# A change to a kernel

A Trainium2 kernel in Tile for eight cores. Each change is traced through the code before it is run; then its result is given, and at the end why.

## The inputs

From the reference program:

~~~python
D_MODEL = 2048
BATCH = 1
SEQ = 256
DEPTH = 2
CHUNK = 64
N_EVEN = (DEPTH + 1) // 2
N_ODD = DEPTH // 2
POOL_WIDTH = D_MODEL // 2
POOL_WINDOWS = (2, 4, 8, 16)
POOL_GROUP = POOL_WIDTH // len(POOL_WINDOWS)
GLA_HEADS = 4
GLA_DV = (D_MODEL // 2) // GLA_HEADS
GLA_DK = GLA_DV // 2
GLA_GATE_RANK = 16
GLA_TAU = 16.0
OFF_Q = POOL_WIDTH
OFF_K = OFF_Q + GLA_HEADS * GLA_DK
OFF_V = OFF_K + GLA_HEADS * GLA_DK
OFF_R = OFF_V + GLA_HEADS * GLA_DV
OFF_LR = OFF_R + GLA_HEADS * GLA_DV
P_AB = OFF_LR + GLA_GATE_RANK
MIX_AB = POOL_WIDTH + GLA_HEADS * GLA_DV
ATT_HEADS = 16
ATT_HEAD_DIM = D_MODEL // ATT_HEADS
ATT_PAST_CHUNKS = 8
REL_CLIP = 256
FFN_DIM = 5504
CONV_WIDTH = 3
ALPHA = (2.0 * DEPTH) ** 0.25
BETA = (8.0 * DEPTH) ** -0.25
LN_EPS = 1e-5
kernel_name = "hybrid_pool_gla_chunkattn_deepnorm_adaln"
_drawn_inputs = setup_float32
def setup_float32(seed: int = 0) -> dict:
    key = jax.random.key(0)
    ks = jax.random.split(key, 20)
    D = D_MODEL
    def nrm(k, shape, scale):
        return jax.random.normal(k, shape, jnp.float32) * scale
    return {
        "x": nrm(ks[0], (BATCH, SEQ, D), 1.0),
        "c": nrm(ks[1], (BATCH, D), 1.0),
        "w_ada": nrm(ks[2], (DEPTH, D, 6 * D), 0.2 * D ** -0.5),
        "b_ada": nrm(ks[3], (DEPTH, 6 * D), 0.01),
        "ln_g": 1.0 + nrm(ks[4], (DEPTH, 2, D), 0.02),
        "ln_b": nrm(ks[5], (DEPTH, 2, D), 0.02),
        "w_in_ab": nrm(ks[6], (N_EVEN, D, P_AB), D ** -0.5),
        "w_gate_lr": nrm(ks[7], (N_EVEN, GLA_GATE_RANK, GLA_HEADS * GLA_DK), GLA_GATE_RANK ** -0.5),
        "b_gate": nrm(ks[8], (N_EVEN, GLA_HEADS * GLA_DK), 0.1),
        "gla_norm_g": 1.0 + nrm(ks[9], (N_EVEN, GLA_HEADS * GLA_DV), 0.02),
        "w_pool": nrm(ks[10], (N_EVEN, len(POOL_WINDOWS), POOL_GROUP, POOL_GROUP), POOL_GROUP ** -0.5),
        "pool_scale": 1.0 + nrm(ks[11], (N_EVEN, POOL_WIDTH), 0.02),
        "w_out_ab": nrm(ks[12], (N_EVEN, MIX_AB, D), BETA * MIX_AB ** -0.5),
        "w_qkv": nrm(ks[13], (N_ODD, D, 3 * D), D ** -0.5),
        "rel_bias": nrm(ks[14], (N_ODD, ATT_HEADS, 2 * REL_CLIP + 1), 0.5),
        "w_o": nrm(ks[15], (N_ODD, D, D), BETA * D ** -0.5),
        "w_up": nrm(ks[16], (DEPTH, D, 2 * FFN_DIM), D ** -0.5),
        "conv_w": nrm(ks[17], (DEPTH, CONV_WIDTH, FFN_DIM), CONV_WIDTH ** -0.5),
        "conv_b": nrm(ks[18], (DEPTH, FFN_DIM), 0.02),
        "w_down": nrm(ks[19], (DEPTH, FFN_DIM, D), BETA * FFN_DIM ** -0.5),
    }
def setup_float32(seed=0):
    import zlib
    import numpy as np
    out = dict(_drawn_inputs(seed))
    spreads = {}
    factors = {'b_ada': 5.477,
     'w_gate_lr': 3.425,
     'b_gate': 8.0,
     'gla_norm_g': 8.0,
     'pool_scale': 8.0,
     'conv_b': 8.0}
    for name, (base, spread) in spreads.items():
        noise = np.random.default_rng([zlib.crc32(name.encode()), seed]).standard_normal(out[name].shape)
        drawn = base * np.exp(spread * noise) if base else spread * noise
        out[name] = __import__('jax').numpy.asarray(drawn.astype(out[name].dtype))
    for name, factor in factors.items():
        out[name] = (out[name] * factor).astype(out[name].dtype)
    return out
def setup_inputs():
    return {k: jnp.asarray(v).astype(jnp.bfloat16) for k, v in setup_float32(0).items()}
~~~

## The kernel

This version passes the check below.

~~~python
import numpy as np
import ml_dtypes
from concourse import mybir
import concourse.bass as bass
F32 = mybir.dt.float32
BF = mybir.dt.bfloat16
I32 = mybir.dt.int32
AF = mybir.ActivationFunctionType
OP = mybir.AluOpType
AX = mybir.AxisListType
ET = mybir.EngineType
CORES = ("core_a", "core_b", "hbm")
GROUPS = [list(range(8))]
ALPHA = 4.0 ** 0.25
EPS = 1e-5
NT = 16
T = 128
OWN = 16
WINDOWS = (2, 4, 8, 16)
def input_shard_spec():
    return {
        "c": (None, CORES),
        "w_ada": (None, CORES, None),
        "w_down": (None, CORES, None),
        "conv_w": (None, None, CORES),
        "conv_b": (None, CORES),
        "w_o": (None, CORES, None),
        "rel_bias": (None, CORES, None),
    }
def _tables():
    ident = np.eye(128, dtype=np.float32)
    anti = ident[::-1].copy()
    j = np.arange(128)[:, None]
    i = np.arange(128)[None, :]
    gmask = ((j // 64 == i // 64) & (j <= i)).astype(np.float32)
    base = np.concatenate([ident, anti, gmask], axis=1)
    pools = []
    cnts = []
    for w in WINDOWS:
        s_src = np.arange(256)[:, None]
        s_dst = np.arange(256)[None, :]
        cnt = np.minimum(np.arange(1, 257), w).astype(np.float32)
        m = ((s_src <= s_dst) & (s_src > s_dst - w)).astype(np.float32)
        m = m - (s_src == s_dst) * cnt[None, :]
        pools.append(np.concatenate([m[:128, :128], m[:128, 128:], m[128:, 128:]], axis=1))
        cnts.append((1.0 / cnt)[None, :])
    return base.astype(ml_dtypes.bfloat16), np.stack(pools).astype(ml_dtypes.bfloat16), np.stack(cnts).astype(np.float32)
def kernel(tc, ins, outs):
    nc = tc.nc
    base_np, pool_np, cnt_np = _tables()
    base_d = nc.inline_tensor(base_np, name="tbl_base")
    pool_d = nc.inline_tensor(pool_np, name="tbl_pool")
    cnt_d = nc.inline_tensor(cnt_np, name="tbl_cnt")
    pid = nc.partition_id()
    out = outs[0]
    from contextlib import ExitStack
    with ExitStack() as es:
        W = es.enter_context(tc.sbuf_pool(name="wts", bufs=1))
        WA = es.enter_context(tc.sbuf_pool(name="wada", bufs=12))
        C = es.enter_context(tc.sbuf_pool(name="consts", bufs=1))
        A = es.enter_context(tc.sbuf_pool(name="acts", bufs=2))
        PM = es.enter_context(tc.psum_pool(name="pmm", bufs=3))
        PA = es.enter_context(tc.psum_pool(name="paux", bufs=2))
        PL = es.enter_context(tc.psum_pool(name="pln", bufs=2))
        PD = es.enter_context(tc.psum_pool(name="pada", bufs=1))
        base = C.tile([128, 384], BF, name="base")
        pmat = C.tile([128, 384], BF, name="pmat")
        icnt = C.tile([128, 256], F32, name="icnt")
        ccol = C.tile([128, 2], BF, name="ccol")
        early = W.tile([128, 3, 4096], BF, name="early", tag="wd")
        xnat = early[:, 0, :].rearrange("p (g d) -> p g d", g=2)
        xT = early[:, 1, :].rearrange("p (t k) -> p t k", t=16)
        u0 = early[:, 2, :].rearrange("p (t k) -> p t k", t=16)
        vst = [C.tile([128, 128], BF, name="vst%d" % i) for i in range(5)]
        wg = C.tile([16, 128], BF, name="wg")
        wpool = C.tile([128, 2, 128], BF, name="wpool")
        bT = C.tile([128, 2, 2, 128], BF, name="bT")
        ident = base[:, 0:128]
        anti = base[:, 128:256]
        gmask = base[:, 256:384]
        yr_ = [C.tile([128, 8, 256], BF, name="yr%d" % g) for g in range(2)]
        ug_ = [C.tile([128, 8, 256], BF, name="ug%d" % g) for g in range(2)]
        ae_ = [C.tile([128, 8, n], F32, name="ae%d" % i) for i, n in enumerate((48, 48, 32))]
        cc = es.enter_context(tc.collective(replica_groups=GROUPS, shared_outs=[x_[:] for x_ in yr_ + ug_ + ae_], sems=23))
        es.enter_context(tc.manual_schedule(engines={ET.PE, ET.DVE, ET.Activation, ET.Pool, ET.SP}))
        nsem = [0]
        def xchg(dst, src, **kw):
            sem = cc.sems[nsem[0]]
            nsem[0] += 1
            inc = cc.remote_dma_broadcast_einops(dst, src, remote_sem=sem, **kw)
            cc.wait_inc(sem, inc, acquire=[dst])
        q2 = nc.scalar
        q2.dma_start(out=ccol[:], in_=ins["c"].rearrange("o (p k) -> p (o k)", k=2))
        q2.dma_start(out=base[:], in_=base_d[:, :])
        q2.dma_start(out=vst[1][0:96, :], in_=ins["b_ada"][0].rearrange("(r f) -> r f", f=128))
        q2.dma_start(out=vst[4][0:1, :], in_=ins["gla_norm_g"][0:1, bass.ds(pid * 128, 128)])
        q2.dma_start(out=vst[4][1:2, :], in_=ins["pool_scale"][0:1, bass.ds(pid * 128, 128)])
        q2.dma_start(out=vst[4][2:3, :], in_=ins["b_gate"][0:1, bass.ds((pid // 2) * 128, 128)])
        q1 = nc.sync
        small = [
            lambda: q1.dma_start(out=wg[:], in_=ins["w_gate_lr"][0][:, bass.ds((pid // 2) * 128, 128)]),
            lambda: q1.dma_start(out=pmat[:], in_=pool_d[:, :, :].rearrange("w a b -> (w a) b")[bass.ds((pid // 2) * 128, 128), :]),
            lambda: q1.dma_start(out=icnt[:], in_=cnt_d[:, :, :].rearrange("w o s -> (w o) s")[bass.ds(pid // 2, 1), :].broadcast_to([128, 256])),
            lambda: q1.dma_start(out=wpool[:], in_=ins["w_pool"][0].rearrange("g (k c) d -> c (g k) d", c=128)[:, bass.ds((pid // 2) * 2, 2), bass.ds((pid % 2) * 128, 128)]),
        ]
        def late_loads():
            q = nc.gpsimd
            q.dma_start(out=vst[0][0:64, :], in_=ins["ln_g"].rearrange("l i (t f) -> (l i t) f", f=128))
            q.dma_start(out=vst[0][64:128, :], in_=ins["ln_b"].rearrange("l i (t f) -> (l i t) f", f=128))
            q.dma_start(out=vst[2][0:96, :], in_=ins["b_ada"][1].rearrange("(r f) -> r f", f=128))
            q.dma_start(out=vst[3][0:24, 0:112], in_=ins["conv_w"][:, :, 0:448].rearrange("l i (r f) -> (l i) r f", f=112))
            q.dma_start(out=vst[3][24:36, 0:120], in_=ins["conv_w"][:, :, 448:688].rearrange("l i (r f) -> (l i) r f", f=120))
            q.dma_start(out=vst[3][36:44, 0:112], in_=ins["conv_b"][:, 0:448].rearrange("l (r f) -> l r f", f=112))
            q.dma_start(out=vst[3][44:48, 0:120], in_=ins["conv_b"][:, 448:688].rearrange("l (r f) -> l r f", f=120))
            for h in range(2):
                for k in range(2):
                    a = ins["rel_bias"][0, h, 129 + 128 * k:129 + 128 * k + 128]
                    ap = bass.AP(tensor=a.tensor, offset=a.offset, ap=[[1, 128], [1, 128]])
                    q.dma_start(out=bT[:, h, k, :], in_=ap)
        hist = []
        def wload(out_, in_, us, lim=3.3):
            i = nc.sync.dma_start(out=out_, in_=in_)
            tot = us
            for j in range(len(hist) - 1, -1, -1):
                tot += hist[j][1]
                if tot > lim:
                    tc.add_manual_dep(i.ins, hist[j][0].ins.name, mybir.DependencyInfo(mybir.DependencyClass.Sync, mybir.DependencyReason.DATA), reason="pace")
                    break
            hist.append((i, us))
        wq = nc.sync
        wada = ins["w_ada"]
        w_in = ins["w_in_ab"][0].rearrange("(k p) n -> p k n", p=128)
        wi = W.tile([128, 16, 912], BF, name="wi", tag="mixa")
        wo_ = W.tile([128, 2, 2048], BF, name="wo_", tag="mixb")
        def load_win():
            p2 = pid // 2
            cols = [
                (896, None, 16),
                (768, p2 * 128 + 1536, 128),
                (640, p2 * 128 + 1024, 128),
                (512, pid * 128 + 3072, 128),
                (0, p2 * 256 + 2048, 256),
                (256, p2 * 256, 256),
            ]
            for dst, off, n in cols:
                for k0 in ((0, 8) if n > 16 else (0,)):
                    kn = 8 if n > 16 else 16
                    s = w_in[:, k0:k0 + kn, bass.ds(off, n)] if off is not None else w_in[:, k0:k0 + kn, 4096:4112]
                    wload(wi[:, k0:k0 + kn, dst:dst + n], s, 1.5 if n > 16 else 0.9, 4.6)
                    if small:
                        small.pop(0)()
        def load_wout():
            w = ins["w_out_ab"][0]
            for k in range(2):
                for h in range(2):
                    wload(wo_[:, k, h * 1024:(h + 1) * 1024], w[bass.ds(pid * 128 + k * 1024, 128), h * 1024:(h + 1) * 1024], 0.8)
        JC = ((0, 336), (336, 352))
        JT = ((0, 112), (112, 112), (224, 112), (336, 112), (448, 120), (568, 120))
        def load_up(l):
            wu = ins["w_up"][l].rearrange("(k p) n -> p k n", p=128)
            ts = []
            for ci, (c0, cn) in enumerate(JC):
                g_ = W.tile([128, 16, cn], BF, name="wug%d%d" % (l, ci), tag="wug%d" % ci)
                a_ = W.tile([128, 16, cn], BF, name="wua%d%d" % (l, ci), tag="wua%d" % ci)
                for t_, off in ((g_, 5504 + c0), (a_, c0)):
                    for k0 in (0, 4, 8, 12):
                        wload(t_[:, k0:k0 + 4, :], wu[:, k0:k0 + 4, bass.ds(pid * 688 + off, cn)], 1.05)
                ts.append((g_, a_))
            return ts
        def load_down(l):
            wd = W.tile([128, 6, 2048], BF, name="wd%d" % l, tag="wd")
            w = ins["w_down"][l]
            for q in range(4):
                cs = slice(q * 512, (q + 1) * 512)
                for j in (0, 2):
                    wload(wd[0:112, j:j + 2, cs], w[j * 112:(j + 2) * 112, cs].rearrange("(j p) f -> p j f", p=112), 0.73)
                wload(wd[0:120, 4:6, cs], w[448:688, cs].rearrange("(j p) f -> p j f", p=120), 0.78)
            return wd
        wqk = W.tile([128, 16, 768], BF, name="wqk", tag="mixa")
        wo2 = W.tile([128, 2, 2048], BF, name="wo2", tag="mixb")
        def load_qkv():
            w = ins["w_qkv"][0].rearrange("(k p) n -> p k n", p=128)
            for i in (1, 0, 2):
                for k0 in (0, 4, 8, 12):
                    wload(wqk[:, k0:k0 + 4, i * 256:(i + 1) * 256], w[:, k0:k0 + 4, bass.ds(pid * 256 + i * 2048, 256)], 0.8)
            for k in range(2):
                for h in range(2):
                    wload(wo2[:, k, h * 1024:(h + 1) * 1024], ins["w_o"][0][k * 128:(k + 1) * 128, h * 1024:(h + 1) * 1024], 0.8)
        ones = C.tile([128, 128], F32, name="ones")
        nc.vector.memset(ones[:], 1.0 / 2048.0)
        one1 = C.tile([128, 1], F32, name="one1")
        nc.vector.memset(one1[:], 1.0)
        epst = C.tile([128, 1], F32, name="epst")
        nc.vector.memset(epst[:], EPS)
        cmask = C.tile([128, 256], F32, name="cmask")
        nc.vector.memset(cmask[:], 1.0)
        for i in range(4):
            nc.vector.memset(cmask[:, 64 * i:64 * i + 1], 0.0)
        ce = C.tile([128, 2], F32, name="ce")
        nc.scalar.activation(ce[:], ccol[:], AF.Tanh, scale=0.5)
        nc.vector.tensor_scalar(ce[:], ce[:], 0.5, 0.5, op0=OP.mult, op1=OP.add)
        cond = C.tile([128, 2], BF, name="cond")
        nc.vector.tensor_tensor(cond[:], ccol[:], ce[:], OP.mult)
        modT = [C.tile([128, 96], F32, name="mod%d" % l) for l in range(2)]
        vT = [C.tile([128, 128], F32, name="vT%d" % i) for i in range(5)]
        vA_ = C.tile([128, 128], F32, name="vTalpha")
        pd_all = PD.tile([128, 448], F32, name="adaps", tag="ada")
        ada_ps = pd_all[:, 0:192].rearrange("p (l c) -> p l c", l=2)
        ada_w = {}
        def warm(n):
            for _ in range(n):
                nc.tensor.matmul(pd_all[:, 192:448], ident, base[:, 0:256], start=True, stop=True)
        def vec_t(i, rows, cols=128):
            ps = PA.tile([128, 128], BF, name="vtp", tag="aux")
            nc.tensor.transpose(ps[0:cols, 0:rows], vst[i][0:rows, 0:cols], ident[0:rows, 0:rows])
            if i in (1, 4):
                nc.vector.tensor_copy(vT[i][0:cols, 0:rows], ps[0:cols, 0:rows])
            else:
                nc.scalar.copy(vT[i][0:cols, 0:rows], ps[0:cols, 0:rows])
        def ada_load(l, v):
            for h in range(4):
                t = WA.tile([128, 2, 512], BF, name="wa")
                c0 = v * 2048 + h * 512
                wload(t[:], wada[l].rearrange("(p k) f -> p k f", k=2)[:, :, c0:c0 + 512], 0.8)
                ada_w[(l, v, h)] = t
        def ada_mm(l, v):
            for h in range(4):
                wt = ada_w.pop((l, v, h))
                for t in range(4):
                    c = v * 16 + h * 4 + t
                    for k in range(2):
                        nc.tensor.matmul(ada_ps[:, l, c:c + 1], wt[:, k, t * 128:(t + 1) * 128], cond[:, k:k + 1], start=(k == 0), stop=(k == 1))
        ngath = [0]
        def ada_gather(*parts):
            i = ngath[0]
            ngath[0] += 1
            every = ae_[i % 3]
            n = sum(v1 - v0 for _, v0, v1 in parts) * 16
            mine = A.tile([128, n], F32, name="am%d" % i, tag="am", bufs=1)
            o = 0
            for l, v0, v1 in parts:
                w = (v1 - v0) * 16
                nc.scalar.copy(mine[:, o:o + w], ada_ps[:, l, v0 * 16:v1 * 16])
                o += w
            xchg(every[:, :, 0:n], mine[:], repeat="R p f -> S p R f")
            def finish():
                o = 0
                for l, v0, v1 in parts:
                    w = (v1 - v0) * 16
                    m = modT[l][:, v0 * 16:v1 * 16]
                    nc.vector.tensor_reduce(m, every[:, :, o:o + w].rearrange("p r c -> p c r"), axis=AX.X, op=OP.add)
                    nc.vector.tensor_tensor(m, m, vT[1 + l][:, v0 * 16:v1 * 16], OP.add)
                    o += w
            return finish
        def mod(l, v):
            return modT[l][:, v * 16:(v + 1) * 16]
        def lng(l, i, tab=None):
            tab = vT[0] if tab is None else tab
            return tab[:, (l * 2 + i) * 16:(l * 2 + i + 1) * 16]
        def lnb(l, i, tab=None):
            tab = vT[0] if tab is None else tab
            return tab[:, 64 + (l * 2 + i) * 16:64 + (l * 2 + i + 1) * 16]
        def cvw(l, i, j, m):
            if i < 3:
                r = (l * 3 + i) * 4 + j if j < 4 else 24 + (l * 3 + i) * 2 + j - 4
            else:
                r = 36 + l * 4 + j if j < 4 else 44 + l * 2 + j - 4
            return vT[3][0:m, r:r + 1]
        gng = C.tile([128, 1], F32, name="gng")[:]
        psc = vT[4][:, 1:2]
        bgt = vT[4][:, 2:3]
        coef = {}
        def make_coef(l, i):
            if (l, i) == (1, 1):
                return
            ml, s_, c_ = (l, 3, 4) if i == 0 else (l + 1, 0, 1)
            sp = C.tile([128, 16], F32, name="sp%d%d" % (l, i))
            nc.vector.tensor_scalar(sp[:], mod(ml, c_), 1.0, None, op0=OP.add)
            ca = C.tile([128, 16], F32, name="ca%d%d" % (l, i))
            cb = C.tile([128, 16], F32, name="cb%d%d" % (l, i))
            nc.vector.tensor_tensor(ca[:], lng(l, i), sp[:], OP.mult)
            nc.vector.tensor_tensor(cb[:], lnb(l, i), sp[:], OP.mult)
            nc.vector.tensor_tensor(cb[:], cb[:], mod(ml, s_), OP.add)
            coef[(l, i)] = (ca, cb)
        gates = {}
        def make_gate(l, i):
            gp = C.tile([128, 16], F32, name="gp%d%d" % (l, i))
            nc.vector.tensor_scalar(gp[:], mod(l, 2 if i == 0 else 5), 1.0, None, op0=OP.add)
            gates[(l, i)] = gp
        def bc(ap):
            return ap.unsqueeze(2).broadcast_to([128, 16, OWN])
        def bck(ap):
            return ap.unsqueeze(1).broadcast_to([128, 16, OWN])
        def quad(lhs, rhs_list, yp, tq, on_act=False):
            ps = PM.tile([128, 4, 128], F32, name="pj", tag="mm")
            for i in range(4):
                t = tq * 4 + i
                for k, r in enumerate(rhs_list):
                    nc.tensor.matmul(ps[:, i, :], lhs(k, t), r, start=(k == 0), stop=(k == len(rhs_list) - 1))
            o = yp[:, :, tq * 4:tq * 4 + 4, :].rearrange("p s t k -> p t s k")
            i_ = ps[:].rearrange("p t (s k) -> p t s k", s=8)
            if tq % 2 == 0 and not on_act:
                nc.vector.tensor_copy(o, i_)
            else:
                nc.scalar.copy(o, i_)
        def new_yp():
            return A.tile([128, 8, 16, OWN], BF, name="yp", tag="yp")
        def send(g, yp, t0=0, t1=16):
            xchg(yr_[g][:, :, t0 * OWN:t1 * OWN], yp[:, :, t0:t1, :].rearrange("p s t k -> p s (t k)"), rearrange="R p S f -> S p R f")
        def project(lhs, rhs_list, g, hook=None):
            yp = new_yp()
            for tq in range(4):
                quad(lhs, rhs_list, yp, tq, hook is not None)
                if hook is not None:
                    hook(tq)
            send(g, yp)
        xres = [None, None]
        u_of = [None, None]
        FINE = "fine"
        def rsqrt_steps(y, rs, tn, between=None):
            nc.vector.tensor_scalar(y.bitcast(I32), rs.bitcast(I32), -0.5, 1597466888.0, op0=OP.mult, op1=OP.add)
            yield
            for it, c in enumerate((1.5008789, 1.5000006)):
                nc.vector.tensor_tensor(tn, y, y, OP.mult)
                if it == 0 and between is not None:
                    between()
                yield
                nc.vector.scalar_tensor_tensor(tn, tn, -0.5, rs, op0=OP.mult, op1=OP.mult)
                yield
                nc.vector.scalar_tensor_tensor(y, tn, c, y, op0=OP.add, op1=OP.mult)
                yield
        def rsqrt(*a):
            for _ in rsqrt_steps(*a):
                pass
        def ln(l, i, g, nh=1):
            yr = yr_[g]
            ys = PL.tile([128, 16, OWN], F32, name="ys", tag="ln")
            gp = gates[(l, i)]
            v = A.tile([128, 16, OWN], F32, name="v", tag="v", bufs=2)
            sq = A.tile([128, 16, OWN], F32, name="sq", tag="sq", bufs=1)
            st = A.tile([128, nh, 2, OWN], F32, name="st", tag="st%d" % nh, bufs=2)
            w = 16 // nh
            for h in range(nh):
                ts = slice(h * w, (h + 1) * w)
                for r in range(8):
                    nc.tensor.matmul(ys[:, ts, :].rearrange("p t k -> p (t k)"), ident, yr[:, r, h * w * OWN:(h + 1) * w * OWN], start=(r == 0), stop=(r == 7))
                nc.vector.tensor_tensor(v[:, ts, :], ys[:, ts, :], gp[:, ts].unsqueeze(2).broadcast_to([128, w, OWN]), OP.mult)
                nc.vector.tensor_tensor(v[:, ts, :], v[:, ts, :], xres[g][:, ts, :], OP.add)
                nc.scalar.activation(sq[:, ts, :], v[:, ts, :], AF.Square)
                nc.vector.tensor_reduce(st[:, h, 0, :], v[:, ts, :].rearrange("p t k -> p k t"), axis=AX.X, op=OP.add)
                nc.vector.tensor_reduce(st[:, h, 1, :], sq[:, ts, :].rearrange("p t k -> p k t"), axis=AX.X, op=OP.add)
                yield
            mp = PL.tile([128, 2, OWN], F32, name="mp", tag="ln")
            for h in range(nh):
                nc.tensor.matmul(mp[:].rearrange("p a k -> p (a k)"), ones[:], st[:, h, :, :].rearrange("p a k -> p (a k)"), start=(h == 0), stop=(h == nh - 1))
            mm = A.tile([128, 2, OWN], F32, name="mm", tag="mmv")
            nc.vector.tensor_copy(mm[:], mp[:])
            rs = A.tile([128, OWN], F32, name="rs", tag="rs")
            nc.vector.scalar_tensor_tensor(rs[:], mm[:, 0, :], -1.0, mm[:, 0, :], op0=OP.mult, op1=OP.mult)
            yield FINE
            xm = A.tile([128, 16, OWN], F32, name="xm", tag="xm", bufs=2)
            nc.vector.tensor_tensor(xm[:], v[:], bck(mm[:, 0, :]), OP.subtract)
            nc.vector.tensor_tensor(rs[:], mm[:, 1, :], rs[:], OP.add)
            yield FINE
            nc.vector.tensor_scalar(rs[:], rs[:], 0.0, EPS, op0=OP.max, op1=OP.add)
            yield FINE
            y = A.tile([128, OWN], F32, name="y", tag="y")
            tn = A.tile([128, OWN], F32, name="tn", tag="tn")
            last = (l, i) == (1, 1)
            ca, cb = (lng(l, i), lnb(l, i)) if last else (coef[(l, i)][0][:], coef[(l, i)][1][:])
            tmp = A.tile([128, 16, OWN], F32, name="tmpu", tag="tmpu", bufs=1)
            for _ in rsqrt_steps(y[:], rs[:], tn[:], lambda: nc.vector.tensor_tensor(tmp[:], xm[:], bc(ca), OP.mult)):
                yield FINE
            nc.vector.tensor_tensor(tmp[:], tmp[:], bck(y[:]), OP.mult)
            if not last:
                us = A.tile([128, 16, OWN], BF, name="us", tag="us", bufs=2)
                nc.vector.tensor_tensor(us[:], tmp[:], bc(cb), OP.add)
                ug = ug_[g]
                xchg(ug[:], us[:].rearrange("p t k -> p (t k)"), repeat="R p f -> S p R f")
                u_of[g] = lambda t: ug[:, :, t * OWN:(t + 1) * OWN]
                yield
                xr = A.tile([128, 16, OWN], F32, name="xr%d" % g, tag="xr%d" % g, bufs=1)
                nc.vector.tensor_tensor(xm[:], xm[:], bck(y[:]), OP.mult)
                nc.vector.tensor_tensor(xr[:], xm[:], bc(lng(l, i, vA_)), OP.mult)
                nc.vector.tensor_tensor(xr[:], xr[:], bc(lnb(l, i, vA_)), OP.add)
                xres[g] = xr
                return
            xf = A.tile([128, 2, OWN, 8], BF, name="xf", tag="us", bufs=2)
            for h in range(2):
                nc.vector.tensor_tensor(xf[:, h, :, :].rearrange("p k q -> p q k"), tmp[:].rearrange("p (q h) k -> p h q k", h=2)[:, h], cb.rearrange("p (q h) -> p h q", h=2)[:, h].unsqueeze(2).broadcast_to([128, 8, OWN]), OP.add)
            yield
            fo = PA.tile([128, 2, 128], BF, name="fo", tag="aux")
            for h in range(2):
                nc.tensor.transpose(fo[:, h, :], xf[:, h, :, :].rearrange("p k q -> p (k q)"), ident)
            xo = A.tile([128, 2, 128], BF, name="xo", tag="vn")
            nc.vector.tensor_copy(xo[:], fo[:])
            xe = ug_[g]
            xchg(xe[:], xo[:].rearrange("p h f -> p (h f)"), repeat="R p f -> S p R f")
            oa = out[0, g * 128:g * 128 + 128, :]
            o_ap = bass.AP(tensor=oa.tensor, offset=oa.offset, ap=[[256, 128], [16 * 2048, 8], [1, 256]])
            nc.sync.dma_start(out=o_ap, in_=xe[:])
        def go(gen, n=1):
            for _ in range(n):
                while next(gen, None) is FINE:
                    pass
        def weave(*gens):
            live = list(gens)
            while live:
                for g_ in list(live):
                    if next(g_, None) is not FINE:
                        live.remove(g_)
        DK = 128 ** -0.5
        def mixer0(u0, hookB):
            def u(k, g=None):
                return u0[:, k, :] if g is None else u0[:, k, g * 128:(g + 1) * 128]
            lp = PA.tile([16, 256], F32, name="lp", tag="aux")
            for k in range(16):
                nc.tensor.matmul(lp[:], wi[:, k, 896:912], u(k), start=(k == 0), stop=(k == 15))
            lrT = A.tile([16, 256], BF, name="lrT", tag="lrT", bufs=1)
            nc.vector.tensor_copy(lrT[:], lp[:])
            kq = PM.tile([128, 2, 256], F32, name="kq", tag="mm")
            gps = PA.tile([128, 256], F32, name="gps", tag="aux")
            for i, c0 in ((0, 768), (1, 640)):
                for k in range(16):
                    nc.tensor.matmul(kq[:, i, :], wi[:, k, c0:c0 + 128], u(k), start=(k == 0), stop=(k == 15))
                if i == 0:
                    nc.tensor.matmul(gps[:], wg[:], lrT[:], start=True, stop=True)
            vec_t(4, 3)
            nc.vector.tensor_scalar(gng, vT[4][:, 0:1], 0.5, None, op0=OP.mult)
            ab = A.tile([128, 256], F32, name="ab", tag="sq", bufs=1)
            nc.scalar.activation(ab[:], gps[:], AF.Abs, bias=bgt)
            nc.scalar.activation(ab[:], ab[:], AF.Exp, scale=-1.0)
            nc.scalar.activation(ab[:], ab[:], AF.Ln, bias=one1[:])
            la = A.tile([128, 256], F32, name="la", tag="tmpu", bufs=1)
            nc.vector.tensor_scalar(la[:], gps[:], bgt, 0.0, op0=OP.add, op1=OP.min)
            nc.vector.tensor_tensor(la[:], la[:], ab[:], OP.subtract)
            bcum = A.tile([128, 256], F32, name="bcum", tag="v", bufs=2)
            nc.vector.tensor_tensor_scan(bcum[:], cmask[:], la[:], 0.0, op0=OP.mult, op1=OP.add)
            eb = A.tile([128, 256], F32, name="eb", tag="eb", bufs=1)
            enb = A.tile([128, 256], F32, name="enb", tag="xm", bufs=2)
            nc.scalar.activation(eb[:], bcum[:], AF.Exp, scale=1.0 / 16.0)
            nc.scalar.activation(enb[:], bcum[:], AF.Exp, scale=-1.0 / 16.0)
            pr = PM.tile([128, 256], F32, name="pr", tag="mm")
            for k in range(16):
                nc.tensor.matmul(pr[:], wi[:, k, 512:640], u(k), start=(k == 0), stop=(k == 15))
            qd = A.tile([128, 256], BF, name="qd", tag="qd", bufs=1)
            nc.vector.scalar_tensor_tensor(qd[:], kq[:, 1, :], DK, eb[:], op0=OP.mult, op1=OP.mult)
            kf = A.tile([128, 256], F32, name="kf", tag="xm", bufs=2)
            nc.vector.tensor_tensor(kf[:], kq[:, 0, :], enb[:], OP.mult)
            kb = A.tile([128, 256], BF, name="kb", tag="kb", bufs=1)
            nc.scalar.copy(kb[:], kf[:])
            kd = A.tile([128, 256], BF, name="kd", tag="kd", bufs=1)
            nc.vector.tensor_tensor(kd[:].rearrange("p (c t) -> p c t", t=64), kf[:].rearrange("p (c t) -> p c t", t=64), eb[:].rearrange("p (c t) -> p c t", t=64)[:, :, 63:64].broadcast_to([128, 4, 64]), OP.mult)
            th = A.tile([128, 256], F32, name="th", tag="sq", bufs=1)
            nc.scalar.activation(th[:], pr[:], AF.Tanh, scale=0.5)
            vn = []
            for g in range(2):
                pv = PM.tile([128, 256], F32, name="pv%d" % g, tag="mm")
                for k in range(16):
                    nc.tensor.matmul(pv[:], u(k, g), wi[:, k, 0:256], start=(k == 0), stop=(k == 15))
                t_ = A.tile([128, 256], BF, name="vn%d" % g, tag="vn")
                if g == 0:
                    nc.vector.tensor_copy(t_[:], pv[:])
                else:
                    nc.scalar.copy(t_[:], pv[:])
                vn.append(t_)
            ktp = PA.tile([128, 2, 128], BF, name="ktp", tag="aux")
            sp = PA.tile([128, 2, 128], F32, name="sp", tag="aux")
            for g in range(2):
                nc.tensor.transpose(ktp[:, g, :], kd[:, g * 128:(g + 1) * 128], ident)
            for g in range(2):
                nc.tensor.matmul(sp[:, g, :], kb[:, g * 128:(g + 1) * 128], qd[:, g * 128:(g + 1) * 128], start=True, stop=True)
            kdn = A.tile([128, 2, 128], BF, name="kdn", tag="kdn", bufs=1)
            nc.scalar.copy(kdn[:], ktp[:])
            sm = A.tile([128, 2, 128], BF, name="sm", tag="sm", bufs=1)
            nc.vector.tensor_tensor(sm[:], sp[:], gmask.unsqueeze(1).broadcast_to([128, 2, 128]), OP.mult)
            rc = A.tile([128, 256], F32, name="rc", tag="tmpu", bufs=1)
            nc.vector.scalar_tensor_tensor(rc[:], th[:], 1.0, pr[:], op0=OP.add, op1=OP.mult)
            pn = []
            nbs = [None]
            nfs = []
            pps = [PM.tile([128, 256], F32, name="pp%d" % g, tag="mm") for g in range(2)]
            def pool_mm(g, k0, k1):
                for k in range(k0, k1):
                    nc.tensor.matmul(pps[g][:], u(k, g), wi[:, k, 256:512], start=(k == 0), stop=(k == 15))
                if k1 == 16:
                    t_ = A.tile([128, 256], BF, name="pn%d" % g, tag="pn")
                    nc.scalar.copy(t_[:], pps[g][:])
                    pn.append(t_)
            def chunk_state(c):
                up = PA.tile([128, 256], F32, name="up", tag="aux")
                r0 = (c % 2) * 64
                nc.tensor.matmul(up[:], kdn[r0:r0 + 64, c // 2, :], vn[c // 2][r0:r0 + 64, :], start=True, stop=True)
                nf = A.tile([128, 256], F32, name="nf", tag="nf")
                if c == 0:
                    nc.vector.tensor_copy(nf[:], up[:])
                else:
                    nc.vector.scalar_tensor_tensor(nf[:], nfs[-1][:], eb[:, c * 64 + 63:c * 64 + 64], up[:], op0=OP.mult, op1=OP.add)
                nb = A.tile([128, 256], BF, name="nb", tag="nb", bufs=3)
                nc.scalar.copy(nb[:], nf[:])
                nbs.append(nb)
                nfs.append(nf)
            pool_mm(0, 0, 4)
            chunk_state(0)
            chunk_state(1)
            pool_mm(0, 4, 16)
            chunk_state(2)
            pool_mm(1, 0, 10)
            op_ = PL.tile([128, 2, 256], F32, name="op_", tag="ln")
            for ci in range(4):
                g, c = ci // 2, ci % 2
                oc = op_[c * 64:(c + 1) * 64, g, :]
                nc.tensor.matmul(oc, sm[:, g, c * 64:(c + 1) * 64], vn[g][:], start=True, stop=(ci == 0))
                if ci > 0:
                    nc.tensor.matmul(oc, qd[:, ci * 64:(ci + 1) * 64], nbs[ci][:], start=False, stop=True)
            pool_mm(1, 10, 16)
            vec_t(0, 128)
            vec_t(2, 96)
            vec_t(3, 48, 120)
            dp = PA.tile([128, 2, 256], F32, name="dp", tag="aux")
            for f in range(2):
                fs = slice(f * 128, (f + 1) * 128)
                nc.tensor.matmul(dp[:, f, 0:128], pn[0][:, fs], pmat[:, 0:128], start=True, stop=True)
                nc.tensor.matmul(dp[:, f, 128:256], pn[0][:, fs], pmat[:, 128:256], start=True, stop=False)
                nc.tensor.matmul(dp[:, f, 128:256], pn[1][:, fs], pmat[:, 256:384], start=False, stop=True)
            ada_mm(0, 2)
            fin02 = ada_gather((0, 2, 3))
            warm(14)
            ba = A.tile([128, 2, 2], F32, name="ba", tag="ba", bufs=1)
            for g in range(2):
                bs = A.tile([128, 6], F32, name="bs", tag="bs")
                nc.vector.bn_stats(bs[:], op_[:, g, :])
                nc.vector.bn_aggr(ba[:, g, :], bs[:])
            dd = A.tile([128, 2, 256], BF, name="dd", tag="dd", bufs=1)
            rs = A.tile([128, 3, 2], F32, name="rs0", tag="rs0", bufs=1)
            nc.vector.tensor_scalar(rs[:, 0, :], ba[:, :, 1], EPS, None, op0=OP.add)
            rsqrt(rs[:, 1, :], rs[:, 0, :], rs[:, 2, :], lambda: nc.vector.tensor_tensor(dd[:], dp[:], icnt[:].unsqueeze(1).broadcast_to([128, 2, 256]), OP.mult))
            yap = PA.tile([128, 256], F32, name="yap", tag="aux")
            for f in range(2):
                nc.tensor.matmul(yap[:], wpool[:, f, :], dd[:, f, :], start=(f == 0), stop=(f == 1))
            warm(5)
            ya = A.tile([128, 256], BF, name="ya", tag="ya", bufs=1)
            nc.scalar.activation(ya[:], yap[:], AF.Copy, scale=psc)
            on = A.tile([128, 2, 128], BF, name="on", tag="on", bufs=1)
            otp = PA.tile([128, 2, 128], BF, name="otp", tag="aux")
            yb = A.tile([128, 256], BF, name="yb", tag="yb", bufs=1)
            for g in range(2):
                nc.vector.tensor_scalar(on[:, g, :], op_[:, g, bass.ds((pid % 2) * 128, 128)], ba[:, g, 0:1], rs[:, 1, g:g + 1], op0=OP.subtract, op1=OP.mult)
            for g in range(2):
                gs = slice(g * 128, (g + 1) * 128)
                nc.tensor.transpose(otp[:, g, :], on[:, g, :], ident)
            for g in range(2):
                gs = slice(g * 128, (g + 1) * 128)
                nc.vector.scalar_tensor_tensor(yb[:, gs], otp[:, g, :], gng, rc[:, gs], op0=OP.mult, op1=OP.mult)
            warm(2)
            for g in range(2):
                gs = slice(g * 128, (g + 1) * 128)
                project(lambda k, t: wo_[:, k, t * 128:(t + 1) * 128], [ya[:, gs], yb[:, gs]], g, hookB if g == 1 else None)
                if g == 0:
                    fin02()
                    make_gate(0, 0)
        kT = [C.tile([128, 256], BF, name="kT%d" % h) for h in range(2)]
        vA = C.tile([128, 2, 256], BF, name="vA")
        def mixer1(g, fill=lambda: None):
            u = u_of[g]
            pq = PM.tile([128, 4, 128], F32, name="pq", tag="mm")
            for i, c0 in enumerate((256, 384, 0, 128)):
                for k in range(16):
                    nc.tensor.matmul(pq[:, i, :], wqk[:, k, c0:c0 + 128], u(k), start=(k == 0), stop=(k == 15))
                if i == 1:
                    yield
            for h in range(2):
                nc.vector.tensor_copy(kT[h][:, g * 128:(g + 1) * 128], pq[:, h, :])
            qT = A.tile([128, 2, 128], BF, name="qT", tag="qT")
            nc.scalar.activation(qT[:], pq[:, 2:4, :], AF.Copy, scale=DK)
            yield
            pv = PM.tile([128, 2, 128], F32, name="pv", tag="mm")
            for i in range(2):
                for k in range(16):
                    nc.tensor.matmul(pv[:, i, :], wqk[:, k, 512 + i * 128:640 + i * 128], u(k), start=(k == 0), stop=(k == 15))
            vt = A.tile([128, 2, 128], BF, name="vt", tag="vt")
            nc.vector.tensor_copy(vt[:], pv[:])
            yield
            nk = (g + 1) * 128
            oT = A.tile([128, 2, 128], BF, name="oT", tag="oT")
            ss = []
            for h in range(2):
                s_ = PA.tile([128, 256], F32, name="s_", tag="aux")
                for b in range(g + 1):
                    nc.tensor.matmul(s_[:, b * 128:(b + 1) * 128], qT[:, h, :], kT[h][:, b * 128:(b + 1) * 128], start=True, stop=False)
                    nc.tensor.matmul(s_[:, b * 128:(b + 1) * 128], bT[:, h, g - b, :], anti, start=False, stop=True)
                ss.append(s_)
            pvt = PL.tile([128, 2, 128], BF, name="pvt", tag="ln")
            for i in range(2):
                nc.tensor.transpose(pvt[:, i, :], vt[:, i, :], ident)
            fill()
            yield FINE
            pbs = []
            for h in range(2):
                s_ = ss[h]
                mx = A.tile([128, 1], F32, name="mx", tag="mx")
                nc.vector.tensor_reduce(mx[:], s_[:, 0:nk], axis=AX.X, op=OP.max, negate=True)
                p_ = A.tile([128, 256], F32, name="p_", tag="nf")
                sm_ = A.tile([128, 1], F32, name="sm_", tag="sm_")
                nc.scalar.activation(p_[:, 0:nk], s_[:, 0:nk], AF.Exp, bias=mx[:], accum_out=sm_[:])
                pbs.append((p_, sm_))
                yield FINE
            nc.scalar.copy(vA[:, g, :], pvt[:].rearrange("p a b -> p (a b)"))
            pTs = []
            for h in range(2):
                p_, sm_ = pbs[h]
                nc.vector.reciprocal(sm_[:], sm_[:])
                yield FINE
                pb = A.tile([128, 256], BF, name="pb", tag="pb")
                nc.vector.tensor_scalar(pb[:, 0:nk], p_[:, 0:nk], sm_[:], None, op0=OP.mult)
                pTs.append(pb)
                yield FINE
            for h in range(2):
                pt = PA.tile([128, 2, 128], BF, name="pt", tag="aux")
                for b in range(g + 1):
                    nc.tensor.transpose(pt[:, b, :], pTs[h][:, b * 128:(b + 1) * 128], ident)
                pT = A.tile([128, 2, 128], BF, name="pT", tag="pT")
                nc.vector.tensor_copy(pT[:, 0:g + 1, :], pt[:, 0:g + 1, :])
                yield FINE
                pTs[h] = pT
            yield
            for h in range(2):
                po = PA.tile([128, 128], F32, name="po", tag="aux")
                for b in range(g + 1):
                    nc.tensor.matmul(po[:], vA[:, b, h * 128:(h + 1) * 128], pTs[h][:, b, :], start=(b == 0), stop=(b == g))
                nc.scalar.copy(oT[:, h, :], po[:])
            yield
            project(lambda k, t: wo2[:, k, t * 128:(t + 1) * 128], [oT[:, 0, :], oT[:, 1, :]], g)
        hist_ = C.tile([128, 2, 6, 2], F32, name="hist_")
        nc.vector.memset(hist_[:], 0.0)
        class Ffn:
            def __init__(self, l, g, wts):
                self.l, self.g, self.wts, self.u = l, g, wts, u_of[g]
                self.hT = A.tile([128, 6, 128], BF, name="hT", tag="hT")
            def up(self, j, mid=lambda: None):
                l, g, u, hT = self.l, self.g, self.u, self.hT
                jo, m = JT[j]
                gt, at = self.wts[j // 3]
                c0 = jo - JC[j // 3][0]
                pf = PM.tile([128, 2, 128], F32, name="pf", tag="mm")
                for w, t_ in ((0, gt), (1, at)):
                    for k in range(16):
                        nc.tensor.matmul(pf[0:m, w, :], t_[:, k, c0:c0 + m], u(k), start=(k == 0), stop=(k == 15))
                mid()
                gt_ = A.tile([128, 130], F32, name="gb", tag="gb")
                gb = gt_[0:m, :]
                o = 0
                nc.scalar.copy(gb[:, 2:130], pf[0:m, 0, :])
                if g == 0:
                    nc.vector.memset(gb[:, 0:2], 0.0)
                    nc.gpsimd.tensor_copy(hist_[0:m, l, j, :], gb[:, 128:130])
                else:
                    nc.vector.tensor_copy(gb[:, 0:2], hist_[0:m, l, j, :])
                t1 = A.tile([128, 128], F32, name="t1", tag="s0")
                nc.scalar.activation(t1[0:m, :], pf[0:m, 0, :], AF.Identity, bias=cvw(l, 3, j, m), scale=cvw(l, 2, j, m))
                nc.vector.scalar_tensor_tensor(t1[0:m, :], gb[:, o + 1:o + 129], cvw(l, 1, j, m), t1[0:m, :], op0=OP.mult, op1=OP.add)
                nc.vector.scalar_tensor_tensor(t1[0:m, :], gb[:, o:o + 128], cvw(l, 0, j, m), t1[0:m, :], op0=OP.mult, op1=OP.add)
                ge = A.tile([128, 128], F32, name="ge", tag="s1")
                nc.scalar.activation(ge[0:m, :], t1[0:m, :], AF.Gelu_apprx_tanh)
                nc.vector.tensor_tensor(hT[0:m, j, :], pf[0:m, 1, :], ge[0:m, :], OP.mult)
            def down(self, wd, q0=0, q1=4, halves=False):
                if q0 == 0:
                    self.yp = new_yp()
                for q in range(q0, q1):
                    quad(lambda k, t: wd[0:JT[k][1], k, t * 128:(t + 1) * 128], [self.hT[0:JT[j][1], j, :] for j in range(6)], self.yp, q)
                if halves:
                    send(self.g, self.yp, q0 * 4, q1 * 4)
                elif q1 == 4:
                    send(self.g, self.yp)
        nc.vector.memset(vst[3][:], 0.0)
        ada_load(0, 0)
        ada_load(0, 1)
        for g in range(2):
            wload(xnat[:, g, :], ins["x"][0][128 * g:128 * (g + 1), :], 1.6)
        load_win()
        load_wout()
        warm(8)
        ada_mm(0, 0)
        warm(5)
        ada_mm(0, 1)
        vec_t(1, 96)
        warm(4)
        fin = ada_gather((0, 0, 2))
        late_loads()
        for g in range(2):
            for tq in range(4):
                ps = PM.tile([128, 4, 128], BF, name="xtp", tag="mm")
                for i in range(4):
                    t = tq * 4 + i
                    nc.tensor.transpose(ps[:, i, :], xnat[:, g, t * 128:(t + 1) * 128], ident)
                o = xT[:, tq * 4:tq * 4 + 4, g * 128:(g + 1) * 128]
                if g == 0 and tq % 2 == 0:
                    nc.vector.tensor_copy(o, ps[:])
                else:
                    nc.scalar.copy(o, ps[:])
        fin()
        sc1p = C.tile([128, 16], F32, name="sc1p")
        nc.vector.tensor_scalar(sc1p[:], mod(0, 1), 1.0, None, op0=OP.add)
        for t in range(16):
            for g in range(2):
                gs = slice(g * 128, (g + 1) * 128)
                if g == 0 or t % 4 == 0:
                    nc.vector.tensor_scalar(u0[:, t, gs], xT[:, t, gs], sc1p[:, t:t + 1], modT[0][:, t:t + 1], op0=OP.mult, op1=OP.add)
                else:
                    nc.scalar.activation(u0[:, t, gs], xT[:, t, gs], AF.Identity, scale=sc1p[:, t:t + 1], bias=modT[0][:, t:t + 1])
        warm(12)
        for g in range(2):
            xres[g] = A.tile([128, 16, OWN], F32, name="xr%d" % g, tag="xr%d" % g, bufs=1)
            nc.vector.tensor_scalar(xres[g][:], xT[:, :, bass.ds(pid * 16 + g * 128, 16)], ALPHA, None, op0=OP.mult)
        for v in (2, 3, 4):
            ada_load(0, v)
        lA, lB = ln(0, 0, 0), ln(0, 0, 1)
        fins = []
        def hookB(tq):
            if tq == 1:
                ada_mm(0, 3)
                ada_mm(0, 4)
                fins.append(ada_gather((0, 3, 5)))
                go(lA)
        mixer0(u0, hookB)
        fin = fins[0]
        for h in range(2):
            nc.vector.memset(bT[0:64, h, 0, 0:64], -1e30)
        nc.vector.tensor_scalar(vA_[:], vT[0][:], ALPHA, None, op0=OP.mult)
        up0 = load_up(0)
        ada_load(0, 5)
        ada_load(1, 0)
        ada_load(1, 1)
        dn0 = load_down(0)
        fin()
        make_coef(0, 0)
        warm(4)
        go(lA)
        warm(10)
        go(lB)
        warm(6)
        fA, fB = Ffn(0, 0, up0), Ffn(0, 1, up0)
        fA.up(0, lambda: go(lB))
        fB.u = u_of[1]
        go(lA)
        fA.up(1)
        go(lB)
        for j in range(2, 6):
            fA.up(j)
        fB.up(0)
        ada_mm(0, 5)
        ada_mm(1, 0)
        ada_mm(1, 1)
        load_qkv()
        for v in (2, 3, 4):
            ada_load(1, v)
        fin = ada_gather((0, 5, 6), (1, 0, 2))
        fA.down(dn0)
        lA, lB = ln(0, 1, 0), ln(0, 1, 1)
        fB.up(1)
        def first():
            fin()
            make_gate(0, 1)
            make_coef(0, 1)
            go(lA)
        fB.up(2, first)
        fB.up(3, lambda: go(lA))
        fB.up(4)
        go(lA)
        fB.up(5)
        mA = mixer1(0, lambda: [ada_mm(1, v) for v in (2, 3, 4)])
        go(mA)
        fB.down(dn0)
        up1 = load_up(1)
        dn1 = load_down(1)
        go(mA, 2)
        go(lB)
        weave(mA, lB)
        fin = ada_gather((1, 2, 5))
        ada_load(1, 5)
        go(mA, 2)
        go(lB)
        mB = mixer1(1, lambda: warm(10))
        go(mB)
        fin()
        make_gate(1, 0)
        make_coef(1, 0)
        lA, lB = ln(1, 0, 0), ln(1, 0, 1)
        go(mB)
        go(lA)
        go(mB)
        weave(lA, mB)
        go(mB, 2)
        go(lA)
        fA = Ffn(1, 0, up1)
        fA.up(0)
        fA.up(1, lambda: go(lB))
        fA.up(2, lambda: go(lB))
        fB = Ffn(1, 1, up1)
        fA.up(3)
        go(lB)
        fA.up(4)
        fA.up(5)
        fB.up(0)
        fB.up(1)
        ada_mm(1, 5)
        fin = ada_gather((1, 5, 6))
        fB.up(2)
        fA.down(dn1)
        lA, lB = ln(1, 1, 0), ln(1, 1, 1, 2)
        fB.up(3)
        fin()
        make_gate(1, 1)
        fB.up(4, lambda: go(lA))
        fB.up(5)
        warm(8)
        go(lA)
        fB.down(dn1, 0, 2, True)
        go(lA)
        fB.down(dn1, 2, 4, True)
        warm(8)
        go(lB)
        warm(8)
        go(lB)
        warm(8)
        go(lB)
        warm(16)
        go(lB)
~~~

## The check

Each version is built for the chip and then run in the instruction-level simulator with its race detector on. The run must end, and the outputs must be finite and agree with the reference within bounds. A version can fail by a data race, a semaphore race, a deadlock, NaN or inf, wrong values, a read of memory that it has not written, or a refusal by the build. The simulator fills memory that was never written with NaN and refuses most reads of bytes that still belong to an earlier tile. Tile gives a tile its slot at its first write; tiles of one tag take their slots in the order in which the code first writes them, while other ready work may be reordered; a deadlock over slots is found when the kernel is built.

## Change 1, to the kernel above

~~~diff
--- before.py
+++ after.py
@@ -525,7 +525,7 @@
                 nc.tensor.matmul(dp[:, f, 128:256], pn[1][:, fs], pmat[:, 256:384], start=False, stop=True)
             ada_mm(0, 2)
             fin02 = ada_gather((0, 2, 3))
-            warm(14)
+            warm(3)
             ba = A.tile([128, 2, 2], F32, name="ba", tag="ba", bufs=1)
             for g in range(2):
                 bs = A.tile([128, 6], F32, name="bs", tag="bs")
@@ -538,7 +538,7 @@
             yap = PA.tile([128, 256], F32, name="yap", tag="aux")
             for f in range(2):
                 nc.tensor.matmul(yap[:], wpool[:, f, :], dd[:, f, :], start=(f == 0), stop=(f == 1))
-            warm(5)
+            warm(4)
             ya = A.tile([128, 256], BF, name="ya", tag="ya", bufs=1)
             nc.scalar.activation(ya[:], yap[:], AF.Copy, scale=psc)
             on = A.tile([128, 2, 128], BF, name="on", tag="on", bufs=1)
@@ -724,32 +724,37 @@
                 go(lA)
         mixer0(u0, hookB)
         fin = fins[0]
-        for h in range(2):
-            nc.vector.memset(bT[0:64, h, 0, 0:64], -1e30)
-        nc.vector.tensor_scalar(vA_[:], vT[0][:], ALPHA, None, op0=OP.mult)
         up0 = load_up(0)
         ada_load(0, 5)
         ada_load(1, 0)
         ada_load(1, 1)
         dn0 = load_down(0)
-        fin()
-        make_coef(0, 0)
+        def fin_steps(f, l, i):
+            f()
+            yield FINE
+            make_coef(l, i)
+            yield FINE
         warm(4)
-        go(lA)
+        weave(lA, fin_steps(fin, 0, 0))
         warm(10)
         go(lB)
         warm(6)
         fA, fB = Ffn(0, 0, up0), Ffn(0, 1, up0)
         fA.up(0, lambda: go(lB))
+        for h in range(2):
+            nc.vector.memset(bT[0:64, h, 0, 0:64], -1e30)
+        nc.vector.tensor_scalar(vA_[:], vT[0][:], ALPHA, None, op0=OP.mult)
         fB.u = u_of[1]
         go(lA)
         fA.up(1)
         go(lB)
         for j in range(2, 6):
             fA.up(j)
+            if j == 4:
+                ada_mm(0, 5)
+            if j == 5:
+                ada_mm(1, 0)
         fB.up(0)
-        ada_mm(0, 5)
-        ada_mm(1, 0)
         ada_mm(1, 1)
         load_qkv()
         for v in (2, 3, 4):
@@ -768,13 +773,17 @@
         fB.up(4)
         go(lA)
         fB.up(5)
-        mA = mixer1(0, lambda: [ada_mm(1, v) for v in (2, 3, 4)])
+        ada_mm(1, 2)
+        warm(6)
+        fB.down(dn0)
+        mA = mixer1(0, lambda: ada_mm(1, 4))
         go(mA)
-        fB.down(dn0)
         up1 = load_up(1)
         dn1 = load_down(1)
-        go(mA, 2)
+        go(mA)
         go(lB)
+        go(mA)
+        ada_mm(1, 3)
         weave(mA, lB)
         fin = ada_gather((1, 2, 5))
         ada_load(1, 5)
~~~

### Trace

1. The diff, hunk by hunk.
 - `warm(14)` becomes `warm(3)` and `warm(5)` becomes `warm(4)` in `mixer0`. Both write `pd_all[:, 192:448]`.
 - The `bT` memsets and the `vA_` scale move from after `mixer0` to after `fA.up(0, ...)`.
 - `fin(); make_coef(0, 0); go(lA)` becomes `weave(lA, fin_steps(fin, 0, 0))`. This touches `ae_[2]`, `modT[0]` and `coef`.
 - `ada_mm(0, 5)` and `ada_mm(1, 0)` move behind `fA.up(4)` and `fA.up(5)`. They touch `ada_ps` and tag `wa`.
 - `fB.down(dn0)` moves ahead of `go(mA)`, with `ada_mm(1, 2)` and `warm(6)` in front. `ada_mm(1, 4)` is the fill, `ada_mm(1, 3)` comes before the weave, and the second and third `go(mA)` are split around `go(lB)`. Tags `mm`, `ln`, `aux` and `yp` are touched.

2. Fewer warms. `warm` multiplies `ident` by `base[:, 0:256]` with `start=True, stop=True`, and nothing reads columns 192:448. Does a later step use the count? No semaphore value in the text depends on it. The removal only changes timing on TensorE.

3. Warm and the ada sums share one bank: 448 fp32 is 1792 bytes of 2048. The Trainium skill, on PSUM, says a `first_mm` matmul clears the written bits of the whole bank, not the data. Can the new `warm(6)` after `ada_mm(1, 2)` spoil that sum? Each ada column is `k=0` with start, then `k=1` with stop, adjacent in issue. The skill states that matmuls start and complete in program order, so no warm falls between the pair. `ada_mm(1, 2)` is complete before `warm(6)`, and its columns 128:144 of the bank (l=1, 96+32) keep their data. Closed.

4. Can ScalarE's copy of `ada_ps` in `ada_gather` collide with a moved matmul on that bank? Both go through the same tile `pd_all`, and Tile serializes same-bank pairs of two engines within a tensor. `ada_mm(1, 2)` waits for gather 3's copies, which are earlier in code. Those copies wait only on work that is earlier in code, so there is no cycle.

5. The weave. How far is `lA` at that point? In `hookB`, `go(lA)` ran it to the first plain `yield`: `ys`, `v`, `sq` and `st` are written, and `gates[(0, 0)]` was set when g was 0. The rounds are then:
 - Round 1: `lA` does `mp`, `mm`, `rs` and yields FINE; `fin_steps` runs `f()`, yields FINE.
 - Round 2: `lA` does `xm` and `rs` plus; `fin_steps` runs `make_coef(0, 0)`.
 - Round 3: `lA` does the max and EPS; `fin_steps` is exhausted, `next(g_, None)` gives None, and it is removed.
 - Round 4: `lA` evaluates `coef[(l, i)][0][:]`. The key was set in round 2, so no KeyError.
 - Later rounds: the rsqrt steps, then `us`, `xchg` and a plain `yield`, which removes `lA`.
 This ends exactly where the old `go(lA)` ended. `fin` is passed as an argument, so its later rebinding does not matter. `weave` and `FINE` are defined above.

6. Inputs of `make_coef(0, 0)`: `mod(0, 4)` and `mod(0, 3)` come from gather 2, parts `(0, 3, 5)`, reduced in `f()`. `lng`/`lnb` come from `vT[0]`, written by `vec_t(0, 128)` in `mixer0`. Everything is written first. VectorE now does the `mm` copy before waiting for `ae_[2]`. Could that wait depend on something behind it? The senders need only `ada_mm(0, 3)`, `ada_mm(0, 4)` and a ScalarE copy, all issued earlier on every core. No cycle.

7. `ae_` reuse across cores: gathers 0 to 5 land in indices 0,1,2,0,1,2. The next remote write into `ae_[2]` is gather 5 in layer 1. Is the later `fin` read still before it? The read feeds `ca`/`cb`, these feed `us`, and `us` goes to every core through `ug_[0]`; every core consumes that in `fA.up(0)`, long before gather 5. Gather 3 writes `ae_[0]`, read by the first `fin` before `u0`. Gather 4 writes `ae_[1]`, read by `fin02` in `mixer0`. Both are ordered by the `yr_`/`ug_` exchanges in between.

8. Moved `vA_`: who reads it? Only the third stage of `ln`. `lA` stages: `hookB`, the weave, then `go(lA)` after the moved write. `lB` stages: `go(lB)` (first), the mid of `fA.up(0)` (second, stopping at the `yield` after `xchg`), then `go(lB)` after `fA.up(1)` (third). The write of `vA_` sits after lB's second stage and before either third stage. In range.

9. Moved `bT` memset: the loads are in `late_loads`, and the first reader is `mixer1`'s `bT[:, h, g - b, :]`. The memset stays between them, and Tile orders the DMA, the VectorE write and the TensorE read on that tile.

10. Tag `wa`, 12 slots, four per `ada_load`. (0,2), (0,3), (0,4) are consumed in `mixer0`, so (0,5), (1,0), (1,1) fill 12. `ada_mm` pops (0,5) after `fA.up(4)`, (1,0) after `fA.up(5)`, (1,1) after `fB.up(0)`; `ada_load(1, 2..4)` follows. Then (1,2) is popped after `fB.up(5)`, (1,3) before the weave, (1,4) inside it, and `ada_load(1, 5)` follows all. Every pop has its key, and each reuse of a slot comes after its reader. TensorE waiting for load (1,2) ahead of `fB.down` is a possible hang? Sync holds `load_qkv` and those loads earlier. `wqk`/`wo2` need the slots of `wi`/`wo_`, last read in `mixer0`. The pace dependencies point to earlier loads only. No cycle.

11. `load_up(1)` needs the `wug`/`wua` slots, last read by `fB.up(5)`; `load_down(1)` needs `wd`, last read by `fB.down(dn0)`. Both readers precede the loads in code.

12. The mixer reorder. `mixer1` yields plainly after i=1, after `qT`, after `vt`. Now: `go(mA)` (K), `go(mA)` (Q, `kT`, `qT`), `go(lB)`, `go(mA)` (V, `vt`), `ada_mm(1, 3)`, then the weave starting at the scores, where fill is `ada_mm(1, 4)`. So mA has the same position at the weave as before, and (1,2), (1,3), (1,4) are all summed before `ada_gather((1, 2, 5))`.

13. Is `u_of[0]` ready at `go(mA)`? It was set by `ln(0, 1, 0)`'s second stage in `fB.up(3)`'s mid, before `fB.up(4)`. `fB.u` is bound to `ug_[1]`. Fine.

14. PSUM slots. `mm` has 3: `fB.down`'s quads now come before `pq` in code, so `pq` is not held across them and there is less pressure. `ln` has 2: `ys` of lB, then `pvt`, then `mp` reuses the slot of `ys`, whose only reader is the `v` multiply in stage one. Nothing new holds an `aux` slot.

15. Remote writes by the earlier `fB.down` send into `yr_[1]`: remote readers are `ln(0, 0, 1)` stage one. That read feeds the remote core's `ug_[1]` send, which this core's `fB.up` consumed. Closed by data. The order of `xchg` calls, and so of `cc.sems`, is: gather 3, fA send, lA `ug_[0]`, fB send, lB `ug_[1]`, gather 4. It is unchanged.

16. Next write to `ug_[0]` comes from `ln(1, 0, 0)`, which needs every core's `mixer1(0)` projection; that projection depends on V through `vt`, `vA`, `po`, and on K and Q. So the later V read is still ordered.

17. Weighing. No unordered access, missing write, slot cycle or new operand form was found, and no tile is added. The riskiest new access is the read of `coef[(0, 0)]` in the woven `lA`, closed by `make_coef(l, i)` running in round 2 ahead of round 4. The forecast is a pass.

Verdict before the run: it passes the check (chance of passing: 93 in 100).

### Result

The version passed the check.

## Why change 1 passed

A near version read memory that it had not written, or went out of bounds:

~~~text
concourse.bass_interp.WorkerFailure: Worker process crashed during simulation: 1 (exit code 1), 2 (exit code 1), 3 (exit code 1), 4 (exit code 1), 5 (exit code 1), 6 (exit code 1), 7 (exit code 1), 8 (exit code 1)
Worker 1 raised RuntimeError: Attempt to read data for sbuf tensor vTalpha_184 (id: 43) accessed memory that's uninitialized
(The other workers' errors are in this exception's `raised`, and on stderr.)
~~~

From that version to this one:

~~~diff
--- before.py
+++ after.py
@@ -742,9 +742,9 @@
         fA, fB = Ffn(0, 0, up0), Ffn(0, 1, up0)
         fA.up(0, lambda: go(lB))
-        fB.u = u_of[1]
-        go(lA)
         for h in range(2):
             nc.vector.memset(bT[0:64, h, 0, 0:64], -1e30)
         nc.vector.tensor_scalar(vA_[:], vT[0][:], ALPHA, None, op0=OP.mult)
+        fB.u = u_of[1]
+        go(lA)
         fA.up(1)
         go(lB)
~~~

The easiest place to break was the moved write of `vA_`. The tile named "vTalpha" has one writer, `nc.vector.tensor_scalar(vA_[:], vT[0][:], ALPHA, None, op0=OP.mult)`, and is read only in the last stage of a non-final `ln`, in `bc(lng(l, i, vA_))` and `bc(lnb(l, i, vA_))`.

Because `ln` is a generator, those reads are traced where a `go` resumes it. `lA` is advanced in `hookB`, then by the weave to the plain `yield` after `xchg(ug[:], ...)`. The next `go(lA)` traces the reads. Dependencies follow traced order (the language rules), so a read traced before the only write has no producer to wait for.

The near version put `go(lA)` ahead of the `vA_` line. Its message, "sbuf tensor vTalpha_184 ... accessed memory that's uninitialized", names that tile; the reading instruction is not named, likely the `xr` multiply of `lA`. The passing version puts the write after `fA.up(0, lambda: go(lB))` and before `go(lA)`. At that point `lB` has finished only its second stage, and its third waits for `go(lB)` after `fA.up(1)`.

The other risk, the woven `coef[(0, 0)]`, holds: `make_coef` is traced in round 2, its lookup in round 4.

The trace in hindsight. The forecast was right. Step 8 decided it: it lists the stages of `lA` and `lB` and places the `vA_` write "before either third stage", exactly the order the near version broke. Step 17 ranked the woven `coef` read as riskiest, while the near run failed on `vA_`; step 8 had already closed that read by its real line. The pass settles, for the simulator, the doubts about slot cycles in steps 10 to 14 and about the `ae_`, `yr_` and `ug_` rewrites in steps 7, 15 and 16. It says nothing of a run on a chip, which is not run.

To carry over. When a tile's only write is moved among calls that resume generators, find the resume that traces each generator's read of that tile, and check that the write is traced before the earliest one.
